# A change to a kernel

A Trainium2 kernel in raw Bass. Each change is traced through the code before it is run; then its result is given, and at the end why.

## The inputs

From the reference program:

~~~python
D_MODEL = 1024
BATCH = 1
SEQ = 512
DEPTH = 1
HEAD_DIM = 64
A_HEADS = 4
IDX_HEADS = 8
IDX_DIM = 32
DSA_TOPK_MAX = 256
B_HEADS = 4
B_KV_HEADS = 2
WINDOW = 128
C_HEADS = 4
MOBA_BLOCK = 256
MOBA_TOPK = 3
MOBA_Q_CHUNK = 64
D_HEADS = 4
Q_BLOCK = 128
N_BRANCH = 4
BRANCH_WIDTH = 4 * HEAD_DIM
PEER_HEADS = 8
N_KEYS = 128
N_EXPERTS = N_KEYS * N_KEYS
PEER_QDIM = 128
PEER_TOPK = 16
PEER_CHUNK = 128
LN_EPS = 1e-5
NEG_INF = -1e30
DEEPNORM_ALPHA = (2 * DEPTH) ** 0.25
DEEPNORM_BETA = (8 * DEPTH) ** -0.25
IN_WIDTHS = (
    A_HEADS * HEAD_DIM, HEAD_DIM, HEAD_DIM,
    IDX_HEADS * IDX_DIM, IDX_DIM, IDX_HEADS,
    B_HEADS * HEAD_DIM, B_KV_HEADS * HEAD_DIM, B_KV_HEADS * HEAD_DIM,
    C_HEADS * HEAD_DIM, C_HEADS * HEAD_DIM, C_HEADS * HEAD_DIM,
    D_HEADS * HEAD_DIM, D_HEADS * HEAD_DIM, D_HEADS * HEAD_DIM,
    N_BRANCH * D_MODEL,
)
IN_COLS = sum(IN_WIDTHS)
V_COLUMN_GROUPS = (2, 8, 11, 14)
kernel_name = 'hybrid_dsa_swa_moba_stickbreak_peer'
def setup_inputs(seed: int = 0) -> dict:
    key = jax.random.key(seed)
    ks = jax.random.split(key, 13)
    nrm = lambda k, shape: jax.random.normal(k, shape, jnp.float32)
    x = nrm(ks[0], (BATCH, SEQ, D_MODEL))
    bounds = np.concatenate([[0], np.cumsum(IN_WIDTHS)])
    col_scale = np.ones((IN_COLS,), np.float32)
    for gi in V_COLUMN_GROUPS:
        col_scale[bounds[gi]:bounds[gi + 1]] = DEEPNORM_BETA
    w_in = nrm(ks[1], (DEPTH, D_MODEL, IN_COLS)) * (D_MODEL ** -0.5) * jnp.asarray(col_scale)
    w_branch = nrm(ks[2], (DEPTH, N_BRANCH, BRANCH_WIDTH, D_MODEL)) * (BRANCH_WIDTH ** -0.5 * DEEPNORM_BETA)
    w_out = nrm(ks[3], (DEPTH, D_MODEL, D_MODEL)) * (D_MODEL ** -0.5 * DEEPNORM_BETA)
    attn_sinks = 0.5 * nrm(ks[4], (DEPTH, B_HEADS))
    ln1_g = 1.0 + 0.02 * nrm(ks[5], (DEPTH, D_MODEL))
    ln1_b = 0.02 * nrm(ks[6], (DEPTH, D_MODEL))
    peer_wq = nrm(ks[7], (DEPTH, D_MODEL, PEER_HEADS * PEER_QDIM)) * (D_MODEL ** -0.5)
    peer_subkeys = nrm(ks[8], (DEPTH, PEER_HEADS, 2, N_KEYS, PEER_QDIM // 2)) * ((PEER_QDIM // 2) ** -0.5)
    peer_u = nrm(ks[9], (DEPTH, N_EXPERTS, D_MODEL)) * (D_MODEL ** -0.5 * DEEPNORM_BETA)
    peer_v = nrm(ks[10], (DEPTH, N_EXPERTS, D_MODEL)) * ((PEER_HEADS * PEER_TOPK) ** -0.5 * DEEPNORM_BETA)
    ln2_g = 1.0 + 0.02 * nrm(ks[11], (DEPTH, D_MODEL))
    ln2_b = 0.02 * nrm(ks[12], (DEPTH, D_MODEL))
    return {'x': x, 'w_in': w_in, 'w_branch': w_branch, 'w_out': w_out, 'attn_sinks': attn_sinks,
            'ln1_g': ln1_g, 'ln1_b': ln1_b, 'peer_wq': peer_wq, 'peer_subkeys': peer_subkeys,
            'peer_u': peer_u, 'peer_v': peer_v, 'ln2_g': ln2_g, 'ln2_b': ln2_b}
def setup_inputs(seed=0):
    import zlib
    import numpy as np
    out = dict(_drawn_inputs(seed))
    spreads = {}
    factors = {'attn_sinks': 8.0,
     'ln1_g': 2.697,
     'ln1_b': 2.731,
     'peer_wq': 4.89,
     'peer_subkeys': 4.872,
     'peer_u': 5.183,
     'peer_v': 4.875,
     'ln2_g': 2.827,
     'ln2_b': 2.887}
    for name, (base, spread) in spreads.items():
        noise = np.random.default_rng([zlib.crc32(name.encode()), seed]).standard_normal(out[name].shape)
        drawn = base * np.exp(spread * noise) if base else spread * noise
        out[name] = jnp.asarray(drawn.astype(out[name].dtype))
    for name, factor in factors.items():
        out[name] = (out[name] * factor).astype(out[name].dtype)
    return out
~~~

## The kernel

This version passes the check below. Parts that the changes do not touch are left out, as marked.

~~~python
import concourse.bass as bass
from concourse import mybir
F32 = mybir.dt.float32
F32R = mybir.dt.float32r
U32 = mybir.dt.uint32
BF16 = mybir.dt.bfloat16
ALU = mybir.AluOpType
ACT = mybir.ActivationFunctionType
P = 128
S = 512
NT = S // P
DM = 1024
KC = DM // P
HD = 64
SCALE = HD ** -0.5
NH = 4
IH, ID = 8, 32
IDX_SCALE = (IH * ID) ** -0.5
TOPK = 128
EH, EK = 8, 16
NK = 128
ALPHA = 2.0 ** 0.25
EPS = 1e-5
BIG = 1.0e30
UNSEEN = -2.0e38
TAKEN = -3.0e38
SLOPES = [2.0 ** (-8.0 * i / 12) for i in range(1, 13)]
N_IDX = 3
N_FIRST = N_IDX + 6
N_FILL = 29
N_ATT = N_FIRST + N_FILL
N_MERGE = 24
U_OUT = N_ATT + N_MERGE
U_WQ = U_OUT + KC
U_EXP = U_WQ + KC
U_VAL = U_EXP + P
U_END = U_VAL + P
RAW = 4
HI_AHEAD = 3
WARM = 16
LO_AHEAD = 2
TOK = 32
BANK_EXP = N_ATT + 16
DT = S - P
NB = DT // TOK
N_QUAD = DT // 4
MARKED = 8
N_MARK = DT // MARKED
PIECES = 3
FIRST_UNITS, ROUTE_UNITS, MARK_UNITS = 16, 14, 16
TAIL = FIRST_UNITS + 3 * (ROUTE_UNITS + MARK_UNITS)
ROUTE_DOTS, MARK_DOTS = (3, 6, 6), 30
U_SLOTS, V_SLOTS = 5, 6
FMA_START, FMA_END = 2, P - 12
KEPT = 8
GATE_GROUP, GELU_GROUP = 16, 4
def routed_at(j):
    return FIRST_UNITS + (j - 1) * (ROUTE_UNITS + MARK_UNITS)
def dots_before(b):
    return sum(ROUTE_DOTS[:b]) + MARK_DOTS * b
def dots_by(k):
    if k < FIRST_UNITS:
        return 0
    b, at = divmod(k - FIRST_UNITS, ROUTE_UNITS + MARK_UNITS)
    if k >= TAIL:
        return min(P, dots_before(3) + (P - dots_before(3)) * (k - TAIL + 1) // (P - TAIL - 4))
    if at < ROUTE_UNITS:
        return dots_before(b) + ROUTE_DOTS[b] * max(0, at - 6) // (ROUTE_UNITS - 7)
    return dots_before(b) + ROUTE_DOTS[b] + MARK_DOTS * (at - ROUTE_UNITS + 1) // MARK_UNITS
HEADS = [("C", h) for h in range(NH)] + [("D", h) for h in range(NH)] + \
        [("B", h) for h in (0, 2, 1, 3)] + [("A", h) for h in range(NH)]
Y_SLOT = {"A": 0, "B": 2, "C": 4, "D": 6}
SET = {"C": 0, "B": 0, "D": 6, "A": 6}
SLOPE = {"A": SLOPES[0::3], "B": SLOPES[1::3], "C": SLOPES[2::3]}
V_CHUNK = {"A": 0, "C": 1, "D": 3, "B": 5}
UNITS = [("proj", s) for s in (6, 7, 9)] + [("proj", s) for s in range(6)] + \
        [("proj", 6 + s) for s in range(6)] + [("gate", g) for g in (0, 1)] + \
        [("proj", s) for s in (0, 1, 2, 4)] + [("gate", g) for g in (2, 3, 4)] + \
        [("proj", s) for s in (6, 7, 8)] + [("gate", g) for g in range(5, 16)]
assert len(UNITS) == N_ATT
V_UNITS = {2: (9, 0), 7: (4, 1), 8: (5, 2), 13: (10, 3), 14: (11, 4), 20: (4, 5)}
QK_DONE = {"C": 7, "D": 13, "B": 20, "A": 27}
MERGE = []
for _c in range(KC):
    if _c >= NH:
        MERGE += [("gate", 4 * _c + _n) for _n in range(4)]
    MERGE.append(("branch", _c))
assert len(MERGE) == N_MERGE
Y_SPLIT = {25: (0, 1), 26: (2,), 27: (3,), 28: (4,), 29: (5,), 30: (6,)}
N_ITEM = 32
CHOICES = [3] * 8 + [1] * 8 + [2] * 8
assert sum(CHOICES) == 3 * TOPK // 8
V_ORDER = sorted(V_UNITS)
def filled_by(s):
    return 4 if s < -1 else KC + (KC * N_FILL - KC) * (s + 1) // N_ITEM
def units_in(s):
    return range(N_FIRST + (filled_by(s - 1) if s >= 0 else 0) // KC, N_FIRST + filled_by(s) // KC)
def kind_of(s):
    return HEADS[2 * (s // 4)][0]
def soft_item(s):
    return s if s < 8 else s - 8
def keys_of(kind, t):
    return (max(t - 1, 0) * P, (1 if t == 0 else 2) * P) if kind == "B" else (0, (t + 1) * P)
def row_at(kind, t):
    return 2 * P * t if kind == "B" else P * t * (t + 1) // 2
def col_at(kt):
    return S * kt - P * kt * (kt - 1) // 2
def peer_block(nc, xT, x_rows, w_units, u_units, v_rows, u_rows, sinks, ln1_g, ln1_b, subk, ln2_g, ln2_b,
               gelu_d, gate_d, out):
    base = 16512
    def at(name, kb, shape, dt=F32):
        return nc.alloc_sbuf_tensor_at(name, shape, dt, offset=base + int(kb * 1024))
    raw = at("raw", 0, [P, RAW, DM])
    w_hi = at("w_hi", 16, [P, RAW, DM], F32R)
# ... lines 115 to 117 left out
    R = 80
    projT = at("projT", R + 0, [P, 12, S])
    v_tok = at("v_tok", R + 24, [P, 6, NT, P])
    gates = at("gates", R + 36, [P, 16, S])
    y = at("y", R + 68, [P, 8, S])
    x_raw = at("x_raw", R + 68, [P, KC, S])
    row = [at(f"row{i}", R + 84 + 4 * i, [P, 2, S]) for i in range(2)]
    ls = [at(f"ls{i}", R + 92 + 4 * i, [P, 2, S]) for i in range(2)]
    bias = ls[0]
    colw = [at(f"colw{i}", R + 100 + 4 * i, [P, 2, S]) for i in range(2)]
    tmp = at("tmp", R + 108, [P, 2, S])
    dist = at("dist", R + 113, [P, S])
    dist_w = at("dist_w", R + 115, [P, 2 * P])
    dist_a = at("dist_a", R + 116, [P, 1280])
    ident = at("ident", R + 121, [P, P])
    neg_after = at("neg_after", R + 121.5, [P, P])
    neg_ones = at("neg_ones", R + 122, [P, P])
    hide = at("hide", R + 123, [P, P])
    unseen = at("unseen", R + 123.5, [P, P])
    iota = at("iota", R + 124, [P, P])
    small = at("small", R + 124.5, [P, 160])
    numbers = at("numbers", R + 125.25, [P, P, MARKED], BF16)
    mx, nbias, rsum, esink, rinv = (small[:, 8 * i:8 * i + 8].rearrange("p (a t) -> p a t", a=2) for i in range(5))
    top8 = small[:, 40:48]
    sink_t = small[:, 48:52]
    sink8 = small[:, 52:56]
    stats = small[:, 56:104].rearrange("p (t a s) -> p t a s", t=4, a=2)
    mean_var = small[:, 104:112].rearrange("p (t s) -> p t s", t=4)
    var_eps = small[:, 112:116]
    stdev = small[:, 116:120]
    rstd = small[:, 120:124]
    newton = small[:, 124:128]
    keep_hi = [at(f"keep_hi{i}", R + 52 + 4 * i, [P, 2, S], F32R) for i in range(2)]
    keep_lo = [at(f"keep_lo{i}", R + 60 + 4 * i, [P, 2, S], F32R) for i in range(2)]
    after_r = at("after_r", R + 112, [P, P], F32R)
    ones_r = at("ones_r", R + 112.5, [P, P], F32R)
    y_hi = [at(f"y_hi{g}", R + kb, [P, S], F32R) for g, kb in enumerate((32, 34, 0, 2, 4, 6, 8, 10))]
    y_lo = [at(f"y_lo{g}", R + kb, [P, S], F32R) for g, kb in enumerate((12, 14, 18, 20, 22, 26, 28, 30))]
    x_tok = at("x_tok", R + 68, [P, NT, DM])
    m_hi = at("m_hi", R + 84, [P, KC, S], F32R)
    m_lo = at("m_lo", R + 100, [P, KC, S], F32R)
    prod = [at("prod0", R + 24, [P, S]), at("prod1", R + 16, [P, S]),
            at("prod2", R + 116, [P, S]), at("prod3", R + 118, [P, S])]
    wq_hi = at("wq_hi", R + 36, [P, RAW, DM], F32R)
    wq_lo = at("wq_lo", R + 52, [P, RAW, DM], F32R)
    ln_g = at("ln_g", R + 0, [P, DM])
    ln_b = at("ln_b", R + 4, [P, DM])
    sk_raw = at("sk_raw", R + 8, [P, EH, 2 * NK])
    sk_hi = at("sk_hi", R + 16, [P, EH, 2 * NK], F32R)
    sk_lo = at("sk_lo", R + 24, [P, EH, 2 * NK], F32R)
    q_hi = at("q_hi", R + 84, [P, EH, S], F32R)
    q_lo = at("q_lo", R + 100, [P, EH, S], F32R)
    sub = at("sub", R + 36, [P, NT, 2 * EH * NK])
    cand = at("cand", R + 0, [P, EH, 10, 8])
    s_top = at("s_top", R + 8, [P, EH, 2, EK])
    i_top = at("i_top", R + 9, [P, EH, 2, EK], U32)
    c_top = at("c_top", R + 10, [P, EH, EK])
    c_pos = at("c_pos", R + 10.5, [P, EH, EK], U32)
    c_row = at("c_row", R + 11, [P, EH * EK])
    c_col = at("c_col", R + 11.5, [P, EH * EK])
    c_line, c_low, c_eight = (at(f"c_part{i}", R + 4 + 0.5 * i, [P, EH * EK], U32) for i in range(3))
    c_last, c_second, c_other = (at(f"c_part{i}", R + 4 + 0.5 * i, [P, EH * EK]) for i in range(3, 6))
    pick = at("pick", R + 12, [P, 3, P])
    marks = at("marks", R + 14.5, [P, 5, P], BF16)
    g_sum = at("g_sum", R + 15.75, [P, 2, EH])
    g_rest = at("g_rest", R + 120, [P, P])
    match = at("match", R + 28, [P, 2, P, MARKED], BF16)
    left = at("left", R + 16, [P, 2, P, MARKED], BF16)
    right = [at(f"right{i}", R + kb, [P, 2, P, MARKED], BF16) for i, kb in enumerate((20, 24, 2))]
    gelu_t = at("gelu_t", R + 32, [P, 2, DT])
    stage = [at(f"stage{i}", R + 84 + 16 * i, [P, P, TOK]) for i in range(2)]
    eid = at("eid", R + 121.5, [P, P], U32)
    g_own = at("g_own", R + 122, [P, P])
    h_own = at("h_own", R + 122.5, [P, P])
    w_own = at("w_own", R + 123, [P, P])
    u_got = [at(f"u_got{i}", R + kb, [P, DM]) for i, kb in enumerate((36, 40, 116, 44, 48))]
    v_got = [at(f"v_got{i}", R + 84 + 4 * i, [P, DM]) for i in range(V_SLOTS)]
    own = [at(f"own{i}", R + 108 + 4 * i, [P, DM]) for i in range(2)]
    gate_in = [at("gate_in0", R + 0, [P, NB, GATE_GROUP, TOK]), at("gate_in1", 48, [P, NB, GATE_GROUP, TOK])]
    gelu_in = [at(f"gelu_in{i}", R + 56 + 6 * i, [P, GELU_GROUP, DT]) for i in range(2)]
    gh_hi = at("gh_hi", R + 24, [P, 4, DT], F32R)
    gh_lo = at("gh_lo", R + 30, [P, 4, DT], F32R)
    gh = at("gh", R + 52, [P, 2, DT])
    ln2_gt = at("ln2_gt", 72, [P, DM])
    ln2_bt = at("ln2_bt", 76, [P, DM])
    ps = nc.alloc_psum_tensor("ps", [P, 8, S], F32)
    def sem(name):
        return nc.alloc_semaphore(name)
    const_in, kidx_in, xtok_in, ln_in, sk_in, ln2_in, out_done = (sem(n) for n in (
        "const_in", "kidx_in", "xtok_in", "ln_in", "sk_in", "ln2_in", "out_done"))
# ... lines 208 to 229 left out
    route_step, gexp_in, gexp_done, pick_set, pickT_full, pickT_set = (sem(n) for n in (
        "route_step", "gexp_in", "gexp_done", "pick_set", "pickT_full", "pickT_set"))
    match_set, right_set, gate_full, gate_read, marks_step, numbers_set = (sem(n) for n in (
        "match_set", "right_set", "gate_full", "gate_read", "marks_step", "numbers_set"))
    stage_out = [sem(f"stage_out{i}") for i in range(2)]
    eid_set, dot_done, own_gelu, fma_done, own_x = (sem(n) for n in (
# ... lines 236 to 242 left out
    def wait_lo(engine, n):
        if n < U_EXP + LO_AHEAD:
            engine.wait_ge(lo_done, n + 1)
        else:
            first = U_EXP + LO_AHEAD
            if n < first + P:
                engine.wait_ge(lo_pool, n - first + 1)
            else:
                engine.wait_ge(lo_dve, n - first - P + 1)
    def hi_of(n):
        return (wq_hi if U_WQ <= n < U_WQ + RAW else w_hi)[:, n % RAW, :]
    def lo_of(n):
        return (wq_lo if U_WQ <= n < U_WQ + RAW else w_lo)[:, n % RAW, :]
    def pair_slot(p):
        return Y_SLOT[HEADS[2 * p][0]] + p % 2
    def branch_bank(c, n):
        return ps[:, (2 + n if c >= NH else (7, 6, 4, 5)[n] if c % 2 else (2, 3, 0, 1)[n]), :]
    def merged(c):
        return prod[1][:] if c == KC - 1 else branch_bank(c, 3)
    def index_bank(s):
        return ps[:, 2 + s % 4, :]
    with nc.Block() as block:
        @block.sync
        def _(sp):
            def load_unit(n, src):
                if n >= RAW:
                    wait_lo(sp, n - RAW)
                sp.dma_start(raw[:, n % RAW, :], src).then_inc(raw_in[n % RAW], 16)
# ... lines 271 to 273 left out
            for n in range(1, RAW):
                load_unit(n, w_units[n])
            sp.dma_start(sink_t, sinks.to_broadcast([P, NH])).then_inc(const_in, 16)
            for n in range(RAW, U_OUT):
                load_unit(n, w_units[n])
# ... lines 279 to 283 left out
            sp.wait_ge(unit_done, U_OUT)
            sp.dma_start(ln_g[:], ln1_g.to_broadcast([P, DM])).then_inc(ln_in, 16)
            sp.dma_start(ln_b[:], ln1_b.to_broadcast([P, DM])).then_inc(ln_in, 16)
            sp.wait_ge(sk_zero, 1)
            for half in range(2):
# ... lines 289 to 292 left out
            def load_gates(g, part):
# ... lines 294 to 296 left out
                if g == 0:
                    half = GATE_GROUP // 2
                    first = (P - KEPT, 0)[part]
                    sp.dma_start(gate_in[slot][:, :, half * part:half * part + half, :],
                                 gate_d[:, :, first:first + half, :].rearrange("b p j t -> p b j t"))\
                        .then_inc(gate_back[slot], 16)
                else:
                    first = GATE_GROUP * g - KEPT
                    sp.dma_start(gate_in[slot][:, 3 * part:3 * part + 3, :, :],
                                 gate_d[3 * part:3 * part + 3, :, first:first + GATE_GROUP, :]
                                 .rearrange("b p j t -> p b j t")).then_inc(gate_back[slot], 16)
            def load_gelu(m):
                sp.wait_ge(gh_set, GELU_GROUP * (m - 1))
                for s in range(2):
                    sp.wait_ge(gelu_out[s], 16 * (2 * m - 2))
                first = GELU_GROUP * m - KEPT
                sp.dma_start(gelu_in[m % 2][:], gelu_d[:, first:first + GELU_GROUP, :])\
                    .then_inc(gelu_back[m % 2], 16)
            for j in range(P):
# ... lines 316 to 323 left out
            for j in range(P):
                load_unit(U_VAL + j, v_rows[:, (j - KEPT) % P, :])
                if j == 5:
                    sp.wait_ge(unit_done, U_VAL)
                    sp.dma_start(ln2_gt[:], ln2_g.to_broadcast([P, DM])).then_inc(ln2_in, 16)
                    sp.dma_start(ln2_bt[:], ln2_b.to_broadcast([P, DM])).then_inc(ln2_in, 16)
                if j % GELU_GROUP == 0 and j >= 8 and j // GELU_GROUP < P // GELU_GROUP:
                    load_gelu(j // GELU_GROUP)
# ... lines 332 to 344 left out
        def _(pool):
            step = [0]
            def link(ins):
                step[0] += 1
                ins.then_inc(const_step, 1)
                pool.wait_ge(const_step, step[0])
            def select(t, op, fill, base, pattern, mult):
                link(pool.affine_select(out=t, in_=t, compare_op=op, fill=fill, base=base, pattern=pattern,
                                        channel_multiplier=mult))
            def split_lo(n, in_loop=0):
                pool.wait_ge(hi_done, in_loop + n + 1)
                pool.tensor_tensor(lo_of(n), raw[:, n % RAW, :], hi_of(n).bitcast(F32),
                                   ALU.subtract).then_inc(lo_done, 1)
            def times_g(t, g_tile, norm_sem, done):
                pool.wait_ge(norm_sem, t + 1)
                pool.tensor_tensor(x_tok[:, t, :], x_tok[:, t, :], g_tile[:], ALU.mult).then_inc(done, 1)
            exact = dict(allow_small_or_imprecise_dtypes=True)
            link(pool.memset(ident[:], 0.0))
            select(ident[:], ALU.not_equal, 1.0, 0, [[-1, P]], 1)
            split_lo(0)
            link(pool.iota(dist[:], pattern=[[-1, S]], base=S - P, channel_multiplier=1, **exact))
            select(dist[:], ALU.is_ge, BIG, S - P, [[-1, S]], 1)
            link(pool.memset(unseen[:], 0.0))
            select(unseen[:], ALU.is_ge, UNSEEN, 0, [[-1, P]], 1)
            split_lo(1)
            link(pool.iota(dist_w[:], pattern=[[-1, 2 * P]], base=P, channel_multiplier=1, **exact))
            select(dist_w[:], ALU.is_ge, BIG, P, [[-1, 2 * P]], 1)
            select(dist_w[:], ALU.is_gt, BIG, 0, [[1, 2 * P]], -1)
            split_lo(2)
            link(pool.memset(hide[:], 0.0))
            select(hide[:], ALU.is_gt, -BIG, 0, [[1, P]], -1)
            split_lo(3)
            link(pool.memset(neg_after[:], -1.0))
            select(neg_after[:], ALU.is_gt, 0.0, 0, [[-1, P]], 1)
            link(pool.memset(neg_ones[:], -1.0))
            pool.iota(iota[:], pattern=[[1, P]], base=0, channel_multiplier=0, **exact).then_inc(consts, 1)
            pool.iota(numbers[:], pattern=[[1, P], [0, MARKED]], base=0, channel_multiplier=0, **exact)\
                .then_inc(numbers_set, 1)
            for n in range(4, U_EXP + LO_AHEAD):
                if n == U_WQ + RAW:
                    pool.wait_ge(sk_hi_set, 1)
                    pool.tensor_tensor(sk_lo[:], sk_raw[:], sk_hi[:].bitcast(F32), ALU.subtract)\
                        .then_inc(sk_lo_set, 1)
                if n == U_OUT + 4:
                    pool.wait_ge(unit_done, U_OUT)
                    pool.memset(sk_raw[:], 0.0).then_inc(sk_zero, 1)
                split_lo(n)
            def expert_lo(k):
                n = U_EXP + k + LO_AHEAD
                pool.wait_ge(hi_done, n + 1)
                pool.tensor_tensor(w_lo[:, n % RAW, :], raw[:, n % RAW, :], w_hi[:, n % RAW, :].bitcast(F32),
                                   ALU.subtract).then_inc(lo_pool, 1)
            def get_u(e):
                if e >= U_SLOTS:
                    pool.wait_ge(dot_done, e - U_SLOTS + 1)
                elif e == 3:
                    pool.wait_ge(pick_set, 2)
                pool.indirect_dma_start(
                    out=u_got[e % U_SLOTS][:], out_offset=None, in_=u_rows,
                    in_offset=bass.IndirectOffsetOnAxis(ap=eid[:, e:e + 1], axis=0)).then_inc(u_in[e % U_SLOTS], 16)
            def get_v(e):
                if e >= V_SLOTS:
                    pool.wait_ge(fma_done, e - V_SLOTS + 1)
                pool.indirect_dma_start(
                    out=v_got[e % V_SLOTS][:], out_offset=None, in_=v_rows.rearrange("p a d -> (p a) d"),
                    in_offset=bass.IndirectOffsetOnAxis(ap=eid[:, e:e + 1], axis=0)).then_inc(v_in[e % V_SLOTS], 16)
            got = [0]
            def rows_to(n):
                while got[0] < min(n, P):
                    get_u(got[0])
                    got[0] += 1
# ... lines 416 to 433 left out
        def _(act):
            def split_hi(n):
                act.wait_ge(raw_in[n % RAW], 16 * (n // RAW + 1))
                if U_WQ <= n < U_WQ + RAW:
                    act.wait_ge(prod_set, 4 * KC)
                elif U_WQ + RAW <= n < U_EXP:
                    act.wait_ge(unit_done, n - 2 * RAW + 1)
                elif n >= RAW:
                    act.wait_ge(unit_done, n - RAW + 1)
                act.activation(hi_of(n), raw[:, n % RAW, :], ACT.Copy).then_inc(hi_done, 1)
            def projected(n):
                kind, k = UNITS[n]
                act.wait_ge(unit_done, n + 1)
                act.activation(projT[:, k, :] if kind == "proj" else gates[:, k, :], ps[:, n % 2, :], ACT.Copy)\
                    .then_inc(bank_read, 1)
            def v_to_tokens(n):
                act.wait_ge(vt_full, V_ORDER.index(n) + 1)
                act.activation(v_tok[:, V_UNITS[n][1]], ps[:, n % 2, :].rearrange("p (t c) -> p t c", t=NT),
                               ACT.Copy).then_inc(vt_read, 1)
            def relu_scores(first):
                for s in range(first, first + 4):
                    act.wait_ge(score_full, s + 1)
                    if s >= 2:
                        act.wait_ge(idx_added, s - 1)
                    n = (s // IH + 2) * P
                    act.activation(tmp[:, s % 2, :n], index_bank(s)[:, :n], ACT.Relu, scale=IDX_SCALE)\
                        .then_inc(relu_done, 1)
# ... lines 461 to 481 left out
            def keep_high(s):
                n = keys_of("D", s % 4)[1]
                act.wait_ge(softplus_set, s - 8 + 1)
                if s - 8 >= 2:
                    act.wait_ge(t_full, s - 1)
                act.activation(keep_hi[s % 2][:, :, :n], row[s % 2][:, :, :n], ACT.Copy).then_inc(keep_hi_set, 1)
            def weights(s):
                n = keys_of(kind_of(s), s % 4)[1]
                if kind_of(s) != "D":
                    act.wait_ge(t_full, s + 1)
                    if s >= 2:
                        act.wait_ge(pv_done, 2 * (s - 1))
                    act.activation(colw[s % 2][:, :, :n], ps[:, 4:6, :n], ACT.Copy).then_inc(t_read_act, 1)
                else:
                    act.wait_ge(t_read_dve, s - 8 + 1)
                    act.activation(colw[s % 2][:, :, :n], colw[s % 2][:, :, :n], ACT.Exp).then_inc(weight_exp, 1)
            def unit(n):
                if n + HI_AHEAD < U_END:
                    split_hi(n + HI_AHEAD)
                projected(n)
# ... lines 502 to 545 left out
            def merged_high(c):
                act.wait_ge(merge_step, 3 * c + 3)
                act.activation(m_hi[:, c, :], merged(c), ACT.Copy).then_inc(m_hi_set, 1)
            late = 0
            for k, (kind, c) in enumerate(MERGE):
                n = N_ATT + k
                if k > 0:
                    split_hi(n + HI_AHEAD)
                    if MERGE[k - 1][0] == "branch":
                        merged_high(MERGE[k - 1][1])
                if kind == "gate":
                    act.wait_ge(unit_done, n + 1)
                    act.wait_ge(prod_set, 4 * (c // 4 - NH) + 4)
# ... lines 559 to 569 left out
            def root(t, var_sem, std_sem):
                act.wait_ge(var_sem, t + 1)
                act.activation(stdev[:, t:t + 1], var_eps[:, t:t + 1], ACT.Sqrt).then_inc(std_sem, 1)
            def hT_high(t):
                act.wait_ge(hT_full, t + 1)
                act.activation(tok_hi[:, :, t * P:(t + 1) * P],
                               ps[:, 2 * t:2 * t + 2, :].rearrange("p a (c q) -> p (a c) q", c=4), ACT.Copy)\
                    .then_inc(hT_hi, 1)
# ... lines 578 to 601 left out
            def gelu_of(j):
                act.wait_ge(unit_done, U_EXP + j + 1)
                kept = j - (P - KEPT)
                if kept >= 0:
                    to = gelu_in[kept // GELU_GROUP][:, kept % GELU_GROUP, :]
                    act.activation(to, ps[:, j % 2, 0:DT], ACT.Gelu).then_inc(bank_read, 1)
                else:
                    if j >= 2:
                        act.wait_ge(gelu_out[j % 2], 16 * (j // 2))
                    act.activation(gelu_t[:, j % 2, :], ps[:, j % 2, 0:DT], ACT.Gelu).then_inc(bank_read, 1)
                    act.wait_ge(bank_read, BANK_EXP + j + 1)
                    act.dma_start(gelu_d[:, j, :], gelu_t[:, j % 2, :]).then_inc(gelu_out[j % 2], 16)
            def expert_unit(j):
                split_hi(U_EXP + j + HI_AHEAD)
                gelu_of(j)
            def take_gates(q):
                body, quad = q // 8, q % 8
                act.wait_ge(gate_full, q + 1)
                if quad == 0 and body >= 2:
                    act.wait_ge(stage_out[body % 2], 16 * (body // 2))
                act.activation(stage[body % 2][:, :, 4 * quad:4 * quad + 4],
                               ps[:, 2 + q % 3, :].rearrange("p (t j) -> p j t", t=4), ACT.Copy).then_inc(gate_read, 1)
                if quad == 7:
                    store_gates(body)
            def store_gates(body):
                act.wait_ge(gate_read, 8 * body + 8)
                act.dma_start(gate_d[body].rearrange("p j t -> p (j t)"),
                              stage[body % 2][:].rearrange("p j t -> p (j t)")).then_inc(stage_out[body % 2], 16)
            def gate_exp(b):
                act.wait_ge(gexp_in, b + 1)
                act.activation(pick[:, 2, :], pick[:, 2, :], ACT.Exp).then_inc(gexp_done, 1)
# ... lines 633 to 650 left out
            def finish_norm(t):
                root(t, var2_set, std2_set)
                act.wait_ge(shift_set, t + 1)
                act.activation(x_tok[:, t, :], x_tok[:, t, :], ACT.Identity, scale=rstd[:, t:t + 1],
                               bias=newton[:, t:t + 1]).then_inc(norm2_set, 1)
            def gh_high(j):
                act.wait_ge(gh_set, j + 1)
                if j >= 4:
                    act.wait_ge(unit_done, U_VAL + j - 3)
                act.activation(gh_hi[:, j % 4, :], gh[:, j % 2, :], ACT.Copy).then_inc(gh_hi_set, 1)
# ... lines 661 to 680 left out
        def _(dve):
            step = [0]
            def link(ins):
                step[0] += 1
                ins.then_inc(dve_step, 1)
                dve.wait_ge(dve_step, step[0])
# ... lines 687 to 709 left out
            def choose_keys(r):
                t = r // (TOPK // 8) + 1
                n, o = (t + 1) * P, row_at("A", t)
                left_over = dist_a[:, o:o + n]
                link(dve.max(top8, left_over))
                link(dve.match_replace(left_over, top8, left_over, TAKEN))
                if r % (TOPK // 8) == TOPK // 8 - 1:
                    link(dve.tensor_scalar(left_over, left_over, 0.5 * (TAKEN + UNSEEN), BIG, ALU.is_gt, ALU.mult))
                    link(dve.tensor_tensor(left_over, left_over, dist[:, S - n:S], ALU.add))
# ... lines 719 to 779 left out
            def weights(s):
                if kind_of(s) != "D":
                    return
                n = keys_of("D", s % 4)[1]
                dve.wait_ge(t_full, s + 1)
                dve.wait_ge(pv_done, 2 * (s - 1))
                sums = ps[:, 4:6, :].rearrange("p a (u b q) -> p b (a u) q", u=2, b=2)
                dve.tensor_tensor(colw[s % 2][:, :, :n].rearrange("p b (k q) -> p b k q", q=P), sums[:, :, :n // P, :],
                                  ls[s % 2][:, :, :n].rearrange("p b (k q) -> p b k q", q=P), ALU.add)\
                    .then_inc(t_read_dve, 1)
            def keep_low(s):
                n = keys_of("D", s % 4)[1]
                dve.wait_ge(keep_hi_set, s - 8 + 1)
                dve.tensor_tensor(keep_lo[s % 2][:, :, :n], row[s % 2][:, :, :n], keep_hi[s % 2][:, :, :n].bitcast(F32),
                                  ALU.subtract).then_inc(keep_lo_set, 1)
            def store_y(p):
                dve.wait_ge(pv_done, 2 * (4 * p + 4))
                dve.tensor_copy(y[:, pair_slot(p), :], ps[:, 6 + p % 2, :]).then_inc(y_set, 1)
            def y_low(p, y_):
                dve.wait_ge(y_hi_set, p + 1)
                dve.tensor_tensor(y_lo[pair_slot(p)][:], y_, y_hi[pair_slot(p)][:].bitcast(F32), ALU.subtract)\
                    .then_inc(y_lo_set, 1)
# ... lines 802 to 832 left out
            def merged_low(c):
                dve.wait_ge(m_hi_set, c + 1)
                dve.tensor_tensor(m_lo[:, c, :], merged(c), m_hi[:, c, :].bitcast(F32), ALU.subtract).then_inc(m_set, 1)
# ... lines 836 to 851 left out
            def newton_root(t):
                one = slice(t, t + 1)
                link(dve.reciprocal(rstd[:, one], stdev[:, one]))
                link(dve.tensor_scalar(newton[:, one], var_eps[:, one], rstd[:, one], rstd[:, one], ALU.mult, ALU.mult))
                link(dve.tensor_scalar(newton[:, one], newton[:, one], -0.5, 1.5, ALU.mult, ALU.add))
                link(dve.tensor_scalar(rstd[:, one], rstd[:, one], newton[:, one], None, ALU.mult))
# ... lines 858 to 893 left out
            def hT_low(t):
                dve.wait_ge(hT_hi, t + 1)
                dve.tensor_tensor(tok_lo[:, :, t * P:(t + 1) * P],
                                  ps[:, 2 * t:2 * t + 2, :].rearrange("p a (c q) -> p (a c) q", c=4),
                                  tok_hi[:, :, t * P:(t + 1) * P].bitcast(F32), ALU.subtract).then_inc(hT_lo, 1)
            def add_sum(t):
                z = x_tok[:, t, :]
                link(dve.scalar_tensor_tensor(
                    z.rearrange("p (a n) -> p a n", a=2), z.rearrange("p (a n) -> p a n", a=2), ALPHA,
                    ps[:, 2 * t:2 * t + 2, :], ALU.mult, ALU.add))
# ... lines 904 to 916 left out
            def settled(ins):
                n_step[0] += 1
                ins.then_inc(route_step, 1)
                dve.wait_ge(route_step, n_step[0])
            def value_lo(k):
                n = U_VAL + k + LO_AHEAD
                dve.wait_ge(hi_done, n + 1)
                dve.tensor_tensor(w_lo[:, n % RAW, :], raw[:, n % RAW, :], w_hi[:, n % RAW, :].bitcast(F32),
                                  ALU.subtract).then_inc(lo_dve, 1)
            def dot(e):
                dve.wait_ge(u_in[e % U_SLOTS], 16 * (e // U_SLOTS + 1))
                dve.tensor_tensor_reduce(
                    out=u_got[e % U_SLOTS][:], in0=u_got[e % U_SLOTS][:], in1=ps[:, 6:8, :].rearrange("p a n -> p (a n)"), scale=1.0, scalar=0.0,
                    op0=ALU.mult, op1=ALU.add, accum_out=h_own[:, e:e + 1]).then_inc(dot_done, 1)
            def fma(e):
                dve.wait_ge(v_in[e % V_SLOTS], 16 * (e // V_SLOTS + 1))
                if e < 2:
                    dve.tensor_scalar(own[e][:], v_got[e % V_SLOTS][:], w_own[:, e:e + 1], None, ALU.mult)\
                        .then_inc(fma_done, 1)
                else:
                    dve.wait_ge(fma_done, e - 1)
                    dve.scalar_tensor_tensor(own[e % 2][:], v_got[e % V_SLOTS][:], w_own[:, e:e + 1], own[e % 2][:],
                                             ALU.mult, ALU.add).then_inc(fma_done, 1)
            def route(b, dots_here=lambda: None):
# ... lines 941 to 961 left out
                dve.tensor_tensor(cand[:, :, 0:2, :].rearrange("p h a c -> p h (a c)"),
                                  s1[:, :, 0:1].to_broadcast([P, EH, EK]), s2, ALU.add)
                dve.tensor_tensor(cand[:, :, 2:9, :], s1[:, :, 1:8].unsqueeze(3).to_broadcast([P, EH, 7, 8]),
                                  s2[:, :, 0:8].unsqueeze(2).to_broadcast([P, EH, 7, 8]), ALU.add)
                settled(dve.tensor_tensor(cand[:, :, 9, :], s1[:, :, 8:16], s2[:, :, 0:1].to_broadcast([P, EH, 8]),
                                          ALU.add))
                dots_here()
# ... lines 969 to 981 left out
                dve.tensor_tensor(pick[:, 2, :].rearrange("p (h k) -> p h k", h=EH), c_top[:],
                                  c_top[:, :, 0:1].to_broadcast([P, EH, EK]), ALU.subtract).then_inc(gexp_in, 1)
                for h in range(EH):
                    ins = dve.max_index(c_pos[:, h, 8:16], c_top[:, h, 8:16], rows[:, h, :])
# ... lines 986 to 989 left out
                settled(dve.tensor_scalar(c_eight[:], pos, 7, 8, ALU.bitwise_and, ALU.bitwise_or))
                dve.scalar_tensor_tensor(c_last[:], c_line[:], 9.0, c_eight[:], ALU.is_equal, ALU.mult)
                dve.scalar_tensor_tensor(c_second[:], c_line[:], 1.0, c_eight[:], ALU.is_equal, ALU.mult)
                settled(dve.scalar_tensor_tensor(c_other[:], c_line[:], 9.0, c_low[:], ALU.is_lt, ALU.mult))
                dve.scalar_tensor_tensor(c_row[:], c_line[:], -1.0, c_last[:], ALU.add, ALU.max)
# ... lines 995 to 1000 left out
                for p, rank in ((0, c_row), (1, c_col)):
                    settled(dve.tensor_tensor(hot, rank[:].unsqueeze(2).to_broadcast([P, EH * EK, EK]),
                                              iota[:, 0:EK].unsqueeze(1).to_broadcast([P, EH * EK, EK]),
                                              ALU.is_equal))
                    by_head = hot.rearrange("p (h k) c -> p h k c", h=EH)
                    settled(dve.tensor_tensor(by_head, by_head,
                                              i_top[:, :, p, :].unsqueeze(2).to_broadcast([P, EH, EK, EK]), ALU.mult))
                    settled(dve.tensor_reduce(pick[:, p, :], hot, mybir.AxisListType.X, ALU.add))
                    dots_here()
# ... lines 1010 to 1017 left out
                dve.tensor_tensor(to[:].rearrange("p (h k) -> p h k", h=EH), g,
                                  g_sum[:, 1, :].unsqueeze(2).to_broadcast([P, EH, EK]), ALU.mult)\
                    .then_inc(pick_set, 1)
            def spread_picks(b):
                dve.wait_ge(pickT_full, b)
                gate = ps[:, 5, 2 * P:3 * P]
                dve.tensor_copy(marks[:, 0:2, :].rearrange("p a t -> p (a t)"), ps[:, 5, 0:2 * P])
                dve.tensor_copy(marks[:, 2, :], gate).then_inc(marks_step, 1)
                dve.wait_ge(marks_step, 4 * b - 3)
                dve.tensor_tensor(g_rest[:], gate, marks[:, 2, :], ALU.subtract).then_inc(marks_step, 1)
                dve.wait_ge(marks_step, 4 * b - 2)
                dve.tensor_copy(marks[:, 3, :], g_rest[:]).then_inc(marks_step, 1)
                dve.wait_ge(marks_step, 4 * b - 1)
                dve.tensor_tensor(marks[:, 4, :], g_rest[:], marks[:, 3, :], ALU.subtract).then_inc(marks_step, 1)
                dve.wait_ge(marks_step, 4 * b)
            def mark(m):
                s, tok = m % 2, slice(MARKED * (m % (P // MARKED)), MARKED * (m % (P // MARKED)) + MARKED)
                if m == 0:
                    dve.wait_ge(numbers_set, 1)
                if m >= 2:
                    dve.wait_ge(gate_full, 2 * (m - 1))
                first, second, *gate = (marks[:, a, tok].unsqueeze(1).to_broadcast([P, P, MARKED]) for a in range(2 + PIECES))
                if m >= 2:
                    dve.wait_ge(right_set, m - 1)
                dve.tensor_tensor(match[:, m % 2], numbers[:], second, ALU.is_equal).then_inc(match_set, 1)
                dve.tensor_tensor(left[:, s], numbers[:], first, ALU.is_equal)
                dve.wait_ge(match_set, m + 1)
                for i in range(PIECES):
                    ins = dve.tensor_tensor(right[i][:, s], match[:, m % 2], gate[i], ALU.mult)
                ins.then_inc(right_set, 1)
            def times_gelu(j):
                g, m = j // GATE_GROUP, j // GELU_GROUP
                if j >= 2:
                    dve.wait_ge(gh_lo_set, j - 1)
                if j % GATE_GROUP == 0:
                    dve.wait_ge(gate_back[g % 2], 64 * (g // 2 + 1) - (32 if g % 2 == 0 else 0))
                if j < KEPT:
                    dve.wait_ge(bank_read, BANK_EXP + P - KEPT + j + 1)
                elif j % GELU_GROUP == 0:
                    dve.wait_ge(gelu_back[m % 2], 16 * (m // 2))
                dve.tensor_tensor(gh[:, j % 2, :].rearrange("p (b t) -> p b t", b=NB),
                                  gate_in[g % 2][:, :, j % GATE_GROUP, :],
                                  gelu_in[m % 2][:, j % GELU_GROUP, :].rearrange("p (b t) -> p b t", b=NB), ALU.mult)\
                    .then_inc(gh_set, 1)
            def gh_low(j):
                dve.wait_ge(gh_hi_set, j + 1)
                dve.tensor_tensor(gh_lo[:, j % 4, :], gh[:, j % 2, :], gh_hi[:, j % 4, :].bitcast(F32),
                                  ALU.subtract).then_inc(gh_lo_set, 1)
            def add_ffn(t):
                if t == 0:
                    z = x_tok[:, 0, :]
                    dve.wait_ge(fma_done, P)
                    link(dve.scalar_tensor_tensor(z, z, ALPHA, own[0][:], ALU.mult, ALU.add))
                    link(dve.tensor_tensor(z, z, own[1][:], ALU.add))
                else:
                    dve.wait_ge(ffn_full, t)
                    add_sum(t)
            def settle_tile(t):
                z, one = x_tok[:, t, :], slice(t, t + 1)
                add_ffn(t)
                dve.bn_stats(stats[:, t, 0], z[:, 0:S])
                link(dve.bn_stats(stats[:, t, 1], z[:, S:DM]))
                link(dve.bn_aggr(mean_var[:, t], stats[:, t]))
                dve.tensor_scalar(var_eps[:, one], mean_var[:, t, 1:2], EPS, None, ALU.add).then_inc(var2_set, 1)
                dve.wait_ge(std2_set, t + 1)
                newton_root(t)
                dve.tensor_scalar(newton[:, one], mean_var[:, t, 0:1], rstd[:, one], -1.0, ALU.mult, ALU.mult)\
                    .then_inc(shift_set, 1)
            dots, fmas = [0], [0]
            def dots_to(n):
                while dots[0] < min(n, P):
                    dot(dots[0])
                    dots[0] += 1
            def fmas_to(n):
                while fmas[0] < min(n, P):
                    if fmas[0] == 0:
                        dve.wait_ge(own_gelu, 1)
                        settled(dve.tensor_tensor(w_own[:], g_own[:], h_own[:], ALU.mult))
                    fma(fmas[0])
                    fmas[0] += 1
# ... lines 1098 to 1101 left out
            for b in range(1, NT):
# ... lines 1103 to 1105 left out
                for k in range(MARK_UNITS):
                    mark(P // MARKED * (b - 1) + k)
                    dots_to(dots_by(routed_at(b) + ROUTE_UNITS + k))
            for j in range(TAIL, P):
# ... lines 1110 to 1134 left out
        def _(pe):
            def three(out_, l_hi, l_lo, r_hi, r_lo, start, stop):
                pe.matmul(out_, l_hi, r_hi, start=start, stop=False)
                pe.matmul(out_, l_hi, r_lo, start=False, stop=False)
                return pe.matmul(out_, l_lo, r_hi, start=False, stop=stop)
            def project(n, bank):
                wait_lo(pe, n)
                s = n % RAW
                tokens = slice(P, S) if n >= U_EXP else slice(0, S)
                to = ps[:, bank, 0:DT] if n >= U_EXP else ps[:, bank, :]
                for c in range(KC):
                    cols = slice(c * P, (c + 1) * P)
                    last = three(to, w_hi[:, s, cols], w_lo[:, s, cols], tok_hi[:, c, tokens], tok_lo[:, c, tokens],
                                 c == 0, c == KC - 1)
                last.then_inc(unit_done, 1)
            def att_ready(n):
                if n >= 2:
                    pe.wait_ge(bank_read, n - 1)
                if n - 2 in V_UNITS:
                    pe.wait_ge(vt_read, V_ORDER.index(n - 2) + 1)
            def att_unit(n):
                att_ready(n)
                project(n, n % 2)
            def v_to_tokens(n):
                pe.wait_ge(bank_read, n + 1)
                for t in range(NT):
                    last = pe.transpose(ps[:, n % 2, t * P:(t + 1) * P], projT[:, V_UNITS[n][0], t * P:(t + 1) * P],
                                        ident[:])
                last.then_inc(vt_full, 1)
            def index_scores(first):
                pe.wait_ge(kidx_in, 4 * 16)
                for s in range(first, first + 4):
                    t, h = s // IH + 1, s % IH
                    rows = slice(ID * (h % 4), ID * (h % 4) + ID)
                    if s >= 4:
                        pe.wait_ge(relu_done, s - 3)
                    pe.matmul(index_bank(s)[:, :(t + 1) * P], projT[rows, 6 + h // 4, t * P:(t + 1) * P],
                              projT[rows, 8, :(t + 1) * P], start=True, stop=True).then_inc(score_full, 1)
# ... lines 1173 to 1194 left out
            def wait_t_read(s):
                if kind_of(s) == "D":
                    pe.wait_ge(t_read_dve, s - 8 + 1)
                else:
                    pe.wait_ge(t_read_act, soft_item(s) + 1)
# ... lines 1200 to 1295 left out
            def warm_up():
                pe.wait_ge(const_step, 2)
                for _ in range(WARM):
                    pe.matmul(ps[:, 7, 0:P], ident[:], ident[:], start=True, stop=True)
# ... lines 1300 to 1344 left out
            late = 0
            for k, (kind, c) in enumerate(MERGE):
                n = N_ATT + k
                if kind == "gate":
                    pe.wait_ge(bank_read, max(N_ATT + late - 1, N_ATT))
                    if late == 0:
# ... lines 1351 to 1358 left out
            def add_tile(n, t, l_hi, l_lo, start, stop, column):
                s = n % RAW
                tile_ = slice(column * P, (column + 1) * P)
                h = [(ps[:, 2 * t + a, :], w_hi[:, s, a * S:a * S + S], w_lo[:, s, a * S:a * S + S]) for a in range(2)]
                for o, wh, wl in h:
                    pe.matmul(o, l_hi[:, tile_], wh, start=start, stop=False)
                    pe.matmul(o, l_hi[:, tile_], wl, start=False, stop=False)
                for o, wh, wl in h:
                    last = pe.matmul(o, l_lo[:, tile_], wh, start=False, stop=stop)
                return last
            def last_halves(first, t, operands, column):
                tile_ = slice(column * P, (column + 1) * P)
                for a in range(2):
                    o, cols = ps[:, 2 * t + a, :], slice(a * S, a * S + S)
                    for k in range(RAW):
                        s, (l_hi, l_lo) = (first + k) % RAW, operands(k)
                        last = three(o, l_hi[:, tile_], l_lo[:, tile_], w_hi[:, s, cols], w_lo[:, s, cols],
                                     False, k == RAW - 1)
                    last.then_inc(last_full, 1)
            def last_units(first, tiles, ready, operands, full, between, before=0):
                for t in tiles:
                    for k in range(RAW):
                        n = first + k
                        if t == tiles[0]:
                            wait_lo(pe, n)
# ... lines 1384 to 1390 left out
            def transpose_h(t):
                pe.wait_ge(h_set, t + 1)
                for c in range(KC):
                    last = pe.transpose(ps[:, 2 * t + c // 4, (c % 4) * P:(c % 4 + 1) * P],
                                        x_tok[:, t, c * P:(c + 1) * P], ident[:])
                last.then_inc(hT_full, 1)
            def project_half(n, bank, half):
                if half == 0:
                    pe.wait_ge(lo_done, n + 1)
                tokens = slice(half * S // 2, (half + 1) * S // 2)
                for c in range(KC):
                    cols = slice(c * P, (c + 1) * P)
                    last = three(ps[:, bank, tokens], hi_of(n)[:, cols], lo_of(n)[:, cols],
                                 tok_hi[:, c, tokens], tok_lo[:, c, tokens], c == 0, c == KC - 1)
                if half == 1:
                    last.then_inc(unit_done, 1)
# ... lines 1407 to 1440 left out
                    tile_ = slice(t * P, (t + 1) * P)
                    last = three(ps[:, 2 + f % 4, 2 * NK * a:2 * NK * a + 2 * NK], q_hi[:, h, tile_], q_lo[:, h, tile_],
                                 sk_hi[:, h, :], sk_lo[:, h, :], True, True)
                last.then_inc(sub_full, 1)
            def expert_unit(j):
                if j >= 2:
                    pe.wait_ge(bank_read, BANK_EXP + j - 1)
                project(U_EXP + j, j % 2)
            def turn_picks(b):
                pe.wait_ge(pick_set, b + 1)
                for k in range(3):
                    last = pe.transpose(ps[:, 5, k * P:(k + 1) * P], pick[:, k, :], ident[:])
                last.then_inc(pickT_full, 1)
            def gates_of(q):
                s = q // 2 % 2
                pe.wait_ge(right_set, q // 2 + 1)
                if q >= 3:
                    pe.wait_ge(gate_read, q - 2)
                for t in range(4):
                    at_ = 4 * (q % 2) + t
                    for i in range(PIECES):
                        last = pe.matmul(ps[:, 2 + q % 3, t * P:(t + 1) * P], left[:, s, :, at_], right[i][:, s, :, at_],
                                         start=i == 0, stop=i == PIECES - 1)
                last.then_inc(gate_full, 1)
            for j in range(1, FIRST_UNITS):
                expert_unit(j)
            pe.wait_ge(sub_set, 16)
            for b in range(1, NT):
                for k in range(ROUTE_UNITS):
                    expert_unit(routed_at(b) + k)
                turn_picks(b)
                for k in range(MARK_UNITS):
                    expert_unit(routed_at(b) + ROUTE_UNITS + k)
                    for quad in (2 * k, 2 * k + 1):
                        gates_of(32 * (b - 1) + quad)
            for j in range(TAIL, P):
                expert_unit(j)
            def value_unit(j):
                n = U_VAL + j
                wait_lo(pe, n)
                pe.wait_ge(gh_lo_set, j + 1)
                for t in range(1, NT):
                    last = add_tile(n, t, gh_hi[:, j % 4, :], gh_lo[:, j % 4, :], j == 0, False, t - 1)
                last.then_inc(unit_done, 1)
# ... lines 1485 to 1490 left out
def _unit(w):
    return w.reshape(KC, P, P).transpose(1, 0, 2).reshape(P, DM)
def kernel(x, w_in, w_branch, w_out, attn_sinks, ln1_g, ln1_b, peer_wq, peer_subkeys,
# ... lines 1494 to 1497 left out
    a = {k: np.asarray(v) for k, v in dict(
        x=x, w_in=w_in, w_branch=w_branch, w_out=w_out, sinks=attn_sinks, ln1_g=ln1_g, ln1_b=ln1_b,
        wq=peer_wq, subk=peer_subkeys, u=peer_u, v=peer_v, ln2_g=ln2_g, ln2_b=ln2_b).items()}
    names = ["qa", "ka", "va", "qi", "ki", "wi", "qb", "kb", "vb", "qc", "kc", "vc", "qd", "kd", "vd", "g"]
    widths = [256, 64, 64, 256, 32, 8, 256, 128, 128, 256, 256, 256, 256, 256, 256, 4 * DM]
    ends = np.cumsum(widths)
    w = {n: a["w_in"][0][:, e - m:e] for n, m, e in zip(names, widths, ends)}
    def two(n):
        return [w[n][:, :P], w[n][:, P:]]
    cat = lambda *p: np.concatenate(p, axis=1)
    gate = [w["g"][:, (g % 4) * DM + (g // 4) * P:(g % 4) * DM + (g // 4) * P + P] for g in range(32)]
    qb = w["qb"].reshape(DM, 2, 2, HD).transpose(0, 2, 1, 3).reshape(DM, 256)
    proj = two("qi") + [cat(w["va"], w["ki"], w["wi"], w["va"][:, :24])] + \
        two("qc") + two("kc") + two("vc") + two("qd") + two("kd") + two("vd") + \
        [qb[:, :P], qb[:, P:], w["kb"], w["vb"]] + two("qa") + [cat(w["ka"], w["ka"])]
    by_pair = a["w_branch"][0].copy()
    by_pair[1] = by_pair[1].reshape(2, 2, HD, DM).transpose(1, 0, 2, 3).reshape(2 * P, DM)
    proj, units = iter(proj), []
    for kind, k in UNITS:
        units.append(_unit(next(proj) if kind == "proj" else gate[k]))
    for kind, c in MERGE:
        if kind == "gate":
            units.append(_unit(gate[c]))
        else:
            b = by_pair[:, :, c * P:(c + 1) * P].reshape(8, P, P)
# ... lines 1523 to 1540 left out
    args = [nc.dram_tensor(k, v.shape, F32, kind="ExternalInput").ap() for k, v in arrays.items()]
    args.append(nc.dram_tensor("gelu_d", (P, P, DT), F32, kind="Internal").ap())
    args.append(nc.dram_tensor("gate_d", (NB, P, P, TOK), F32, kind="Internal").ap())
    args.append(nc.dram_tensor("out", (S, DM), F32, kind="ExternalOutput").ap())
# ... lines 1545 to 1548 left out
~~~

## The check

Each version is built for the chip and then run in the instruction-level simulator with its race detector on. The run must end, and the outputs must be finite and agree with the reference within bounds. A version can fail by a data race, a semaphore race, a deadlock, NaN or inf, wrong values, a read of memory that it has not written, or a refusal by the build. The simulator fills memory that was never written with NaN and refuses most reads of bytes that still belong to an earlier tile.

## Change 1, to the kernel above

~~~diff
--- before.py
+++ after.py
@@ -136,7 +136,7 @@
     unseen = at("unseen", R + 123.5, [P, P])
     iota = at("iota", R + 124, [P, P])
     small = at("small", R + 124.5, [P, 160])
-    numbers = at("numbers", R + 125.25, [P, P, MARKED], BF16)
+    numbers = at("numbers", R + 125.25, [P, P, 2], BF16)
     mx, nbias, rsum, esink, rinv = (small[:, 8 * i:8 * i + 8].rearrange("p (a t) -> p a t", a=2) for i in range(5))
     top8 = small[:, 40:48]
     sink_t = small[:, 48:52]
@@ -180,10 +180,10 @@
     pick = at("pick", R + 12, [P, 3, P])
     marks = at("marks", R + 14.5, [P, 5, P], BF16)
     g_sum = at("g_sum", R + 15.75, [P, 2, EH])
-    g_rest = at("g_rest", R + 120, [P, P])
-    match = at("match", R + 28, [P, 2, P, MARKED], BF16)
-    left = at("left", R + 16, [P, 2, P, MARKED], BF16)
-    right = [at(f"right{i}", R + kb, [P, 2, P, MARKED], BF16) for i, kb in enumerate((20, 24, 2))]
+    g_rest = at("g_rest", R + 120.5, [P, P])
+    match = at("match", R + 28, [P, 2, MARKED // 2, P, 2], BF16)
+    left = at("left", R + 16, [P, 2, MARKED // 2, P, 2], BF16)
+    right = [at(f"right{i}", R + kb, [P, 2, MARKED // 2, P, 2], BF16) for i, kb in enumerate((20, 24, 2))]
     gelu_t = at("gelu_t", R + 32, [P, 2, DT])
     stage = [at(f"stage{i}", R + 84 + 16 * i, [P, P, TOK]) for i in range(2)]
     eid = at("eid", R + 121.5, [P, P], U32)
@@ -378,7 +378,7 @@
             select(neg_after[:], ALU.is_gt, 0.0, 0, [[-1, P]], 1)
             link(pool.memset(neg_ones[:], -1.0))
             pool.iota(iota[:], pattern=[[1, P]], base=0, channel_multiplier=0, **exact).then_inc(consts, 1)
-            pool.iota(numbers[:], pattern=[[1, P], [0, MARKED]], base=0, channel_multiplier=0, **exact)\
+            pool.iota(numbers[:], pattern=[[1, P], [0, 2]], base=0, channel_multiplier=0, **exact)\
                 .then_inc(numbers_set, 1)
             for n in range(4, U_EXP + LO_AHEAD):
                 if n == U_WQ + RAW:
@@ -1036,11 +1036,13 @@
                     dve.wait_ge(numbers_set, 1)
                 if m >= 2:
                     dve.wait_ge(gate_full, 2 * (m - 1))
-                first, second, *gate = (marks[:, a, tok].unsqueeze(1).to_broadcast([P, P, MARKED]) for a in range(2 + PIECES))
+                first, second, *gate = (marks[:, a, tok].rearrange("p (g t) -> p g t", t=2).unsqueeze(2)
+                                        .to_broadcast([P, MARKED // 2, P, 2]) for a in range(2 + PIECES))
+                each = numbers[:].unsqueeze(1).to_broadcast([P, MARKED // 2, P, 2])
                 if m >= 2:
                     dve.wait_ge(right_set, m - 1)
-                dve.tensor_tensor(match[:, m % 2], numbers[:], second, ALU.is_equal).then_inc(match_set, 1)
-                dve.tensor_tensor(left[:, s], numbers[:], first, ALU.is_equal)
+                dve.tensor_tensor(match[:, m % 2], each, second, ALU.is_equal).then_inc(match_set, 1)
+                dve.tensor_tensor(left[:, s], each, first, ALU.is_equal)
                 dve.wait_ge(match_set, m + 1)
                 for i in range(PIECES):
                     ins = dve.tensor_tensor(right[i][:, s], match[:, m % 2], gate[i], ALU.mult)
@@ -1459,8 +1461,8 @@
                 for t in range(4):
                     at_ = 4 * (q % 2) + t
                     for i in range(PIECES):
-                        last = pe.matmul(ps[:, 2 + q % 3, t * P:(t + 1) * P], left[:, s, :, at_], right[i][:, s, :, at_],
-                                         start=i == 0, stop=i == PIECES - 1)
+                        last = pe.matmul(ps[:, 2 + q % 3, t * P:(t + 1) * P], left[:, s, at_ // 2, :, at_ % 2],
+                                         right[i][:, s, at_ // 2, :, at_ % 2], start=i == 0, stop=i == PIECES - 1)
                 last.then_inc(gate_full, 1)
             for j in range(1, FIRST_UNITS):
                 expert_unit(j)
~~~

### Trace

1. The hunks, in order.
   - a) `numbers` goes from `[P, P, MARKED]` to `[P, P, 2]` BF16, at R+125.25.
   - b) `g_rest` moves from R+120 to R+120.5. `match`, `left` and the three `right` go from `[P, 2, P, 8]` to `[P, 2, 4, P, 2]`, at the same addresses.
   - c) Pool's iota uses pattern `[[1, P], [0, 2]]`.
   - d) In `mark`, the broadcasts of `marks` are rebuilt with four dims, and a view `each` of `numbers` replaces `numbers[:]`.
   - e) In `gates_of`, PE indexes `at_ // 2` and `at_ % 2`.
   - No semaphore, wait or PSUM bank is edited.

2. Sizes.
   - `numbers` was 128·8·2 = 2048 bytes and is now 128·2·2 = 512, so it covers R+125.25 to R+125.75. `small` ends at R+124.5 plus 640 bytes, which is R+125.125. Nothing overlaps and the total shrinks.
   - `match`: 2·4·128·2·2 = 4096 bytes, as 2·128·8·2 was. So `left` is R+16..20, `right` is R+20..24, R+24..28 and R+2..6, and `match` is R+28..32. Each slot s still starts 2048 bytes apart, so slot boundaries are unchanged.

3. Does the moved `g_rest` land on something live? It takes 512 bytes, R+120.5 to R+121.
   - `ident` starts at R+121, so it is adjacent and untouched. `u_got[2]` is R+116..120 and `prod3` ends at R+120.
   - `dist_a` is 1280·4 = 5120 bytes, R+116..121, and covers both the old place (elements 1024..1151) and the new (1152..1279). By `row_at("A", 3)` = 768 both lie in the t=3 row, which holds elements 768..1279.
   - That row belongs to attention. The first `g_rest` write is in `spread_picks(1)`, behind `dve.wait_ge(pickT_full, b)`. PE raises that after its own attention, merge and first expert units in program order, and after `pick_set`.
   - The write and the later read are both DVE's, with `marks_step` waits between (4b−2 before the copy, 4b−1 before the subtract). Closed by those waits and the addresses.

4. The iota. The pattern covers 128·2 = 256 elements, matching `[P, P, 2]`, and writes n at `numbers[:, n, 0]` and `numbers[:, n, 1]`. Values 0..127 are exact in BF16. It still increments `numbers_set`, and `mark(0)` waits for 1 before the first read. No reader can go past the smaller tile: the only printed reads go through `each`, whose extent is 128·2.

5. Are the new operand shapes legal and equal?
   - `marks[:, a, tok]` is `[P, 8]`. The rearrange gives `[P, 4, 2]`, `unsqueeze(2)` gives `[P, 4, 1, 2]`, and the broadcast gives `[P, 4, 128, 2]` with free steps 2, 0, 1.
   - `each` has steps 0, 2, 1 over the same counts. The outputs `match[:, m % 2]`, `left[:, s]` and `right[i][:, s]` are `[P, 4, 128, 2]`, contiguous in 1024 elements. Counts agree at 1024.
   - Is it one dim too many? The Trainium skill's page on DVE scalar operands lists the tensor-tensor layout as three 3-D patterns. Three free dims besides the partition are needed here. The passing kernel's `cand[:, :, 2:9, :]` add uses `[P, EH, 7, 8]` inputs with steps that cannot merge (h, 1, 0 and h, 0, 1). So that rank is accepted by the same instruction, and the new one has the same rank.
   - Starts: `tok` begins at 8·(m mod 16) elements, a multiple of 16 bytes, and all operands are SBUF on partition 0. If the engine now takes its two-per-cycle mode, the inner run of 2 at step 1 starts on a 4-byte boundary, so the pairing is sound. That mode uses no second port for one tensor and changes no values.

6. Do values still mean the same thing? Token τ of the eight lies at g = τ // 2, t = τ % 2.
   - `left[p, s, g, n, t]` = (n equals `marks[p, 0, 8·(m%16)+2g+t]`), the old `left[p, s, n, τ]`. `match` and `right` follow likewise, with `match` and `right` in identical order.
   - PE: q=0 gives `at_` 0..3, groups 0,0,1,1 with parity 0,1,0,1. q=1 gives `at_` 4..7, groups 2,2,3,3. q=95 has m=47, s=1, and `at_` 4..7 again.
   - The operand `left[:, s, at_ // 2, :, at_ % 2]` is `[128, 128]` with an element step of 2. It stays in its group's 512 bytes: start parity·2, last element at 127·4 plus that. `right[i]` matches. `start` at i=0 and `stop` at i=2 are unchanged, so the PSUM result is the same.

7. Could the new layout open a hazard between DVE's next write and PE's reads?
   - First trips: `mark(0)` fills slot 0, `mark(1)` slot 1. PE's quads 0 and 1 wait `right_set` 1, quads 2 and 3 wait 2.
   - `mark(2)` rewrites slot 0 after `gate_full` ≥ 2, that is, after quads 0 and 1, the only readers of slot 0. `mark(20)` waits for 38 = quads 0..37, which includes 36 and 37 of mark 18. `mark(47)` waits for 92, covering quads 90 and 91 of mark 45.
   - `left` has no increment of its own. `right_set` is on the third multiply, issued behind `left` on DVE. The Trainium skill's VectorE page says the next op does not start until the pipe empties, but warns that this DRAIN is not a data-visibility fence. Is something stronger present? `left` is followed by a `match_set` wait that concerns `match`, then two multiplies, and only the third signals. Here three multiplies follow `left` on DVE, the last with a completion semaphore, `right_set`, which covers `left` too and for which PE waits before it reads. The edit leaves this order and the slot's bytes alone.
   - `match` is rewritten after `right_set` ≥ m−1, which means mark m−2's multiplies are done, and the multiplies wait `match_set` ≥ m+1. Closed.

8. What of the route scratch on the same bytes?
   - `cand` is R+0..2.5 and meets `right[2]` slot 0 (R+2..4). `c_line` and its neighbours meet slot 1 (R+4..6). The waits of `route` before those writes are partly left out.
   - In the old layout any 16 bytes of a slot held all eight tokens, so a safe overwrite needed both quads done. Now 512 bytes hold two tokens, so R+2..2.5 holds only tokens 0 and 1 of slot 0. The new need is a subset of the old one, and no wait moved. In the other direction, a `mark` write still covers its whole 2048-byte slot.

9. Weighing. No fault is found in space, rank, order or values. The riskiest new access is PE's `right[i][:, s, at_ // 2, :, at_ % 2]`. It is closed by the DVE write in the same (g, n, t) order and by `pe.wait_ge(right_set, q // 2 + 1)`. Next is the four-dim broadcast, whose rank the `cand` add already has. The remaining doubt is a left-out user of `numbers` or of R+120.5. The forecast is that the version passes.

Verdict before the run: it passes the check (chance of passing: 94 in 100).

### Result

The version passed the check. It also gave the right result on a Trainium2 chip.

## Why change 1 passed

A near version read memory that it had not written, or went out of bounds:

~~~text
RuntimeError: Attempt to read data for sbuf tensor numbers_76 (id: 33) accessed memory that's potentially conflicting with
  - dist_a_68 (line 112, 
~~~

From that version to this one:

~~~diff
--- before.py
+++ after.py
@@ -137,5 +137,5 @@
     iota = at("iota", R + 124, [P, P])
     small = at("small", R + 124.5, [P, 160])
-    numbers = at("numbers", R + 120, [P, P, 2], BF16)
+    numbers = at("numbers", R + 125.25, [P, P, 2], BF16)
     mx, nbias, rsum, esink, rinv = (small[:, 8 * i:8 * i + 8].rearrange("p (a t) -> p a t", a=2) for i in range(5))
     top8 = small[:, 40:48]
~~~

`numbers` is written once, early, by Pool's `pool.iota(numbers[:], pattern=[[1, P], [0, 2]], ...)`, and is first read much later in `mark`. Its bytes must therefore stay untouched through attention. The line that secures this is `numbers = at("numbers", R + 125.25, [P, P, 2], BF16)`: 128·2·2 = 512 bytes, R+125.25 to R+125.75, above `small`, which ends at R+125.125.

The near version placed it at R+120 to R+120.5. `dist_a` is 1280·4 = 5120 bytes, R+116 to R+121, so those bytes are its elements 1024..1151. They lie in the t=3 row, 768..1279, which `choose_keys` rewrites through `left_over`. The message names `numbers` as read and `dist_a` as the conflicting tensor; it is cut off, so the exact writing instruction is only likely one of these. The rule, that most reads of bytes that now belong to another tensor are refused, comes from the check and the message.

`g_rest` may sit at R+120.5 inside `dist_a`, because `spread_picks` runs only after attention, whose row this is (step 3), and rewrites `g_rest` before each use. The layout change itself holds because `match`, `left` and `right` share one (g, n, t) order, and PE indexes it with `at_ // 2` and `at_ % 2`.

The trace in hindsight. The forecast was right. Step 2 decided it: 512 bytes at R+125.25, clear of `small`. Step 3 supplied the extent of `dist_a`, R+116..121, the tensor that breaks the near version, though it applied it only to `g_rest`. Recounted and correct: slots 2048 bytes apart, 1024 elements per operand, q=95 with m=47, waits of 38 for `mark(20)` and 92 for `mark(47)`.

Step 8 rested on left-out waits of `route`, and step 9 kept a doubt about a left-out user of `numbers` or R+120.5. The passing run settles these for the check, as it does the operand rank in step 5, and the chip gave the right result.

To carry over. When a long-lived constant is shrunk or moved at fixed SBUF offsets, compare its byte range with every tensor written between its single early write and its last read; scratch that is rewritten before each use, and used only once the other tensor is dead, can share bytes that the constant cannot.
